# A change to a kernel

A Trainium2 kernel in raw Bass. Each change is traced through the code before it is run; then its result is given, and at the end why.

## The inputs

From the reference program:

~~~python
D_MODEL = 2048
BATCH = 1
SEQ = 256
DEPTH = 1
CTX_LEN = 256
GRID_W = 64
CHUNK = 128
EPS = 1e-6
ADA_CHUNKS = 6
R_HEADS = 8
R_DK = 64
R_DV = 128
R_QK = R_HEADS * R_DK
R_WIDTH = R_HEADS * R_DV
ROPE_BASE = 10000.0
M_HEADS = 4
M_DK = 128
M_DV = 256
M_QK = M_HEADS * M_DK
M_WIDTH = M_HEADS * M_DV
M_CONV = 3
M_N_GATES = 2 * 2 * M_HEADS
P_HEADS = 8
P_NKEYS = 128
P_EXPERTS = P_NKEYS * P_NKEYS
P_DQ = 256
P_TOPK = 16
P_BLOCK = 128
IN_SPLITS = (R_QK, R_QK, R_WIDTH, R_WIDTH, M_QK, M_QK, M_WIDTH, M_WIDTH, M_N_GATES, D_MODEL, D_MODEL)
IN_COLS = 2 * R_QK + 2 * R_WIDTH + 2 * M_QK + 2 * M_WIDTH + M_N_GATES + 2 * D_MODEL
N_MEM = 256
NEG = -1e30
POOL_WINDOWS = (2, 4, 8, 16)
POOL_GROUPS = 4
POOL_GW = D_MODEL // 8
POOL_W = POOL_GROUPS * POOL_GW
SWA_CONFIGS = ((128, 1), (512, 4), (2048, 16))
SWA_GROUPS = 3
SWA_HPG = 4
SWA_HEADS = SWA_GROUPS * SWA_HPG
HEAD_DIM = 128
SWA_QKV = SWA_HEADS * HEAD_DIM
SWA_OUT = SWA_HPG * HEAD_DIM
BLK = 128
GLA_HEADS = 4
def setup_inputs(seed=0):
    out = dict(first_inputs(seed))
    for name, value in second_inputs(seed + 1).items():
        if name != "x":
            out[name + "_2"] = value
    return out
def setup_inputs(seed=0):
    import zlib
    import numpy as np
    out = dict(_drawn_inputs(seed))
    spreads = {}
    factors = {}
    for name, (base, spread) in spreads.items():
        noise = np.random.default_rng([zlib.crc32(name.encode()), seed]).standard_normal(out[name].shape)
        drawn = base * np.exp(spread * noise) if base else spread * noise
        out[name] = jnp.asarray(drawn.astype(out[name].dtype))
    for name, factor in factors.items():
        out[name] = (out[name] * factor).astype(out[name].dtype)
    return out
~~~

## The kernel

This version passes the check below. Parts that the changes do not touch are left out, as marked.

~~~python
from contextlib import ExitStack
import numpy as np
import concourse.bass as bass
from concourse import mybir
F32 = mybir.dt.float32
F32R = mybir.dt.float32r
U32 = mybir.dt.uint32
ALU = mybir.AluOpType
ACT = mybir.ActivationFunctionType
AX = mybir.AxisListType.X
ds = bass.ds
P = 128
T = 256
TB = T // P
# ... lines 15 to 20 left out
R_HEADS, R_DK, R_DV = 8, 64, 128
M_HEADS, M_DK, M_DV = 4, 128, 256
RQ, RK, RV, RG, MQ, MK, MV, MO, MG = 0, 512, 1024, 2048, 3072, 3584, 4096, 5120, 6144
# ... lines 24 to 46 left out
        self.eng, self.sem, self.n, self.moved = eng, sem, 0, 0
# ... lines 48 to 60 left out
    def sem(name):
        held.append(nc.alloc_semaphore(name=name))
        return held[-1]
    return sem
def shape_constants():
# ... lines 66 to 70 left out
    n_ax = R_DK // 4
# ... lines 72 to 74 left out
    rope = np.stack([np.cos(ang), np.sin(ang)], axis=1).reshape(T, -1)
# ... lines 76 to 99 left out
    return {
        "k_ident": np.eye(P, dtype=f), "k_rope": split(rope), "k_rel": split(rel), "k_pos": split(pos),
# ... lines 102 to 145 left out
def phase_opening(nc, e):
    ring, ps, io = e.ring, e.ps, e.io
    with ExitStack() as ctx:
        sem = phase_semaphores(nc, ctx)
        sb = lambda name, shape, dt=F32: ctx.enter_context(nc.sbuf_tensor(name, shape, dt))
        tb_done, cols_out, gates_in, gates_done = sem("tb_done"), sem("cols_out"), sem("gates_in"), sem("gates_done")
        split = e.split
        w_gate = e.lat[:, 0, 0:KB * N_GATES].rearrange("p (k n) -> p k n", n=N_GATES)
# ... lines 154 to 159 left out
        raw, xn = e.cxt[:, :, 0:D], e.lat[:, 1, 0:TB * D].rearrange("p (b d) -> p b d", b=TB)
# ... lines 161 to 170 left out
        stage_rows = e.lat[:, 0, 2 * CG:4 * CG].rearrange("p (h n) -> p h n", h=2)
# ... lines 172 to 189 left out
        bias_of = lambda s, a: e.cols_a[:, a * KB + s * STAGE_K:a * KB + (s + 1) * STAGE_K].rearrange("p (q i) -> p q i", q=2).unsqueeze(3).to_broadcast([P, 2, TILE_K, 2])
# ... lines 191 to 214 left out
        cond_acc = (e.lat[:, 0, LAT_COLS - CG:LAT_COLS], e.lat[:, 1, LAT_COLS - CG:LAT_COLS], e.lat[:, 1, 0:CG], sb("cond_acc", [P, CG])[:])
        ROWS_EACH = ADA2 // SUM_GROUPS
        pick = sb("cond_pick", [P, ROWS_EACH + SUM_M])
        cond_bias, cond_rows = e.lat[:, 0, RG:RG + CG], e.lat[:, 1, RG:RG + CG]
        group_rows = lambda j: slice(SUM_M * j, SUM_M * j + ROWS_EACH)
        bias_zero = sem("cond_bias_zero")
        gate_rows, gates_out, gates_turned = e.lat[0:2 * N_GATES, 0, 0:2 * T], sem("gates_out"), sem("gates_turned")
# ... lines 222 to 271 left out
        def _(act):
# ... lines 273 to 289 left out
            for f in range(PAIRS):
                act.wait_ge(x_turned, f + 1)
                act.activation(e.hT[:, 2 * f:2 * f + 2].rearrange("p k t -> p (k t)"), ps[:, 4 + f % 2], ACT.Copy).then_inc(x_out, 1)
# ... lines 293 to 310 left out
            def columns(c):
# ... lines 312 to 317 left out
                for j in range(width[c]):
# ... lines 319 to 322 left out
                    cols, at = (e.lat[:, j], first) if j < TB else (e.cxt[:, j - TB], at_context)
# ... lines 324 to 328 left out
                    act.activation(dst, src, ACT.Copy).then_inc(cols_out, 1)
# ... lines 330 to 338 left out
            for m in range(TILES):
# ... lines 340 to 343 left out
                if m == 2 * SLOTS:
                    act.wait_ge(gates_in, 16)
                    act.activation(w_gate_hi, w_gate, ACT.Copy).then_inc(gate_hi_ready, 1)
# ... lines 347 to 472 left out
        def _(dve):
# ... lines 474 to 524 left out
            for s in range(STAGES):
# ... lines 526 to 531 left out
                dve.scalar_tensor_tensor(e.scale1[:, here], e.ada[:, KB + s * STAGE_K:KB + (s + 1) * STAGE_K], 1.0,
                                         e.cols_a[:, 96 + s * STAGE_K:96 + (s + 1) * STAGE_K].unsqueeze(2).to_broadcast([P, STAGE_K, 2]),
# ... lines 534 to 568 left out
            step(dve.tensor_tensor(e.gates[:], both[:, :, 0], e.gate_bias[:].unsqueeze(1).to_broadcast([P, 4, N_GATES]), ALU.add))
# ... lines 570 to 583 left out
class WeightSplit:
# ... lines 585 to 592 left out
    def write_hi(self, act, ring, piece, m, halves=(0, 1)):
        slot, turn = piece
        ring.arrived(act, slot, turn)
        for h in halves:
            act.wait_ge(self.free, m * 2 + (h + 1))
            act.activation(self.hi[:, self.place(slot, h)], ring.tile[:, slot, h * self.HALF:(h + 1) * self.HALF], ACT.Copy).then_inc(self.hi_ready, 1)
# ... lines 599 to 646 left out
def phase_first_block(nc, e):
    ring, ps, io, lat, cxt = e.ring, e.ps, e.io, e.lat, e.cxt
    with ExitStack() as ctx:
        sem = phase_semaphores(nc, ctx)
        sb = lambda name, shape, dt=F32: ctx.enter_context(nc.sbuf_tensor(name, shape, dt))
        mix_at = next_place(nc)
        mix = sb("mixer_space", [P, 9216])
        y_split_at = nc.alloc_sbuf_tensor_at("y_split", [P, 2, KB, TB, P], F32R, offset=mix_at)
        split, M0 = e.split, e.split_tiles
        base, w_in = ring.turn, io["w_in"][0]
        G_COLS = ((GR, GR + CG, GR + 2 * CG), (GR + 3 * CG, GM, GM + CG, GM + 2 * CG, GM + 3 * CG))
        COLS = G_COLS[0] + (RG, RG + CG, MO, MO + CG) + G_COLS[1]
        N_COLS, N_OUT = len(COLS), D // CG
        N = N_COLS + 2 * N_OUT
        Y0, W0 = N_COLS, N_COLS + N_OUT
        SLOTS_ALL = N * SLOTS
        gate_r = lambda n: cxt[:, :, n * CG:(n + 1) * CG] if n < 3 else lat[:, :, RQ:RQ + CG]
        col_at = lambda c: MO_LAT + c - MO if MO <= c < MG else c
        gate_m = lambda n: lat[:, :, (RK, MQ, MK, RV)[n]:(RK, MQ, MK, RV)[n] + CG]
        cols_at = [gate_r(0), gate_r(1), gate_r(2)] + [lat[:, :, col_at(c):col_at(c) + CG] for c in COLS[3:7]] + [gate_r(3)] + [gate_m(n) for n in range(N_OUT)]
        cols_fn = [ACT.Sigmoid] * 3 + [ACT.Silu] * 2 + [ACT.Sigmoid] * 7
        GROUPS = N_COLS + 3 * N_OUT
        def group_of(m):
            c, t = divmod(m, SLOTS)
            if c < Y0:
                return c, t, SLOTS
            if c < W0:
                return Y0 + 2 * (c - Y0) + t // 2, t % 2, 2
# ... lines 675 to 681 stand in the diff
        dti = mix[:, 4096:5120].rearrange("p (i s t) -> p i s t", i=2, t=T)
        att = mix[:, 5120:6144].rearrange("p (i s t) -> p i s t", i=2, t=T)
        state = mix[:, 6144:7168].rearrange("p (h e) -> p h e", e=R_DV)
# ... lines 685 to 691 stand in the diff
        by_head = lambda ap, h: ap.rearrange("p b (h e) -> p b h e", h=h)
        sq_of = lambda ap, h: ap.rearrange("p (b h e) -> p b h e", b=TB, h=h)
        J, R, H = 2 * TB, 2 * M_HEADS, M_HEADS
        ew = mix[:, 0:2048].rearrange("p (i j t) -> p i j t", i=2, t=T)
        M = mix[0:R, 2048:2560].rearrange("p (d t) -> p d t", d=2)
        urow, pick = mix[0:R, 2560:3072], mix[0:R, 3072:4096].rearrange("p (r c) -> p r c", c=P)
        causal = mix[:, 4096:5120].rearrange("p (s c) -> p s c", s=TB)
        qT, kT = mix[:, 5120:6144].rearrange("p (h t) -> p h t", t=T), mix[:, 6144:8192].rearrange("p (h t) -> p h t", t=2 * T)
        mz, mu, mw, lf, gsum, us = (mix[:, 8480 + 32 * i:8512 + 32 * i].rearrange("p (j r) -> p j r", j=J) for i in range(6))
        em, den = mix[:, 8672:8688].rearrange("p (b r) -> p b r", b=TB), mix[:, 8688:8692].rearrange("p (b c) -> p b c", b=TB)
        m_stat, mctx = mix[:, 8692:8700].rearrange("p (b h) -> p b h", b=TB), mix[0:R, 8700:8701]
        ltri = mix[:, 8704:9088].rearrange("p (c n) -> p c n", n=P)
        mem_y, m_sq = lat[:, :, RV:RV + 1024], mix[:, 0:2048]
        hs = lambda tb, h: mem_y[:, tb, h * M_DV:(h + 1) * M_DV]
        seq = ((2, 3, 0, 1), (3, 2, 1, 0))
        convs = [(lat, MQ + h * P, h, qT[:, h]) for h in range(H)]
        convs += [(lat, MK + h * P, H + h, kT[:, h, 0:T]) for h in range(H)]
        convs += [(cxt, 1536 + h * P, H + h, kT[:, h, T:2 * T]) for h in range(H)]
        PER_SLOT = 3
        values = lambda j, h: (lat[:, j, MV + h * V_STRIDE:MV + (h + 1) * V_STRIDE] if j < TB else
                               cxt[:, j - TB, 2048 + h * V_STRIDE:2048 + (h + 1) * V_STRIDE])
        value_ones = [cols[:, :, at:at + H * V_STRIDE].rearrange("p b (h e) -> p b h e", e=V_STRIDE)[:, :, :, M_DV] for cols, at in ((lat, MV), (cxt, 2048))]
        max_rows = ps[:, 6:8, V_STRIDE:V_STRIDE + P]
        y_hi, y_lo = y_split_at[:, 0], y_split_at[:, 1]
        y_cols = lambda k: (RG if k < KB // 2 else MO_LAT - KB // 2 * P) + k * P
        m_hi = lambda k: e.hT_hi[:, k].rearrange("p (b t) -> p b t", b=TB)
        m_lo = lambda k: e.lat_split[:, :, y_cols(k):y_cols(k) + P]
        gt1 = lambda n: cxt[:, n, 1536:2048] if n < 2 else lat[:, n - 2, RV + CG:RV + 2 * CG]
        x_again = lambda n: lat[:, :, MV + n * CG:MV + (n + 1) * CG] if n < 2 else cxt[:, :, 2048 + (n - 2) * CG:2048 + (n - 1) * CG]
        prod = mix[:, 8192:9216].rearrange("p (b c) -> p b c", b=TB)
        h2 = e.h2 = nc.alloc_sbuf_tensor_at("h2_tokens", [P, TB, D], F32, offset=mix_at)
        e.h2_at = mix_at
        early_keys, early_shift = (lambda j: cxt[:, j, 0:HP // 2 * P]), (lambda j: lat[:, j, RK:RK + D // 2])
        scale2 = lambda n: lat[:, n // 2, MQ + n % 2 * CG:MQ + (n % 2 + 1) * CG]
        g2 = lambda n: cxt[:, n, 2 * CG:3 * CG] if n < 2 else lat[:, n - 2, RQ:RQ + CG]
# ... lines 727 to 729 left out
        HEAD_AT = [STATE_AT + 3 + h for h in range(R_HEADS)]
# ... lines 731 to 736 left out
        M_GATED = M_NORM + 3
        Y_AT = M_GATED + 1
        columns_at = lambda g: SLOTS * (g + 1) + (3 if g == 0 else 0)
        assert R_GATED[1] < columns_at(7) and Y_AT + FILLS // 2 < SLOTS * Y0
        turn_bank = (X, Y, X, Y, V, U, X, Y)
        m_fill_at = lambda f: SLOTS * (Y0 + f // 2 + 1) + 1
        fill_bank = lambda f: 4 + f % 4
        tables, m_tables, ltri_in, late_in = sem("ret_tables"), sem("m_tables"), sem("ltri_in"), sem("late_in")
        cols_out, out_done = sem("block_cols_out"), sem("block_out_done")
        ls_sems = tuple(sem(f"ls_{n}") for n in ("neg_abs", "exp", "one_plus", "ln"))
        expo_ready, dec_ready, rot_ready, kdec_ready, qdec_ready = sem("expo_ready"), sem("dec_ready"), sem("rot_ready"), sem("kdec_ready"), sem("qdec_ready")
        state_done, state_out, turn_done, turn_out = sem("state_done"), sem("state_out"), sem("turn_done"), sem("turn_out")
        dlog_ready, dexp_ready, att_done, att_ready = sem("dlog_ready"), sem("dexp_ready"), sem("att_done"), sem("att_ready")
        y_done, y_out = sem("ret_y_done"), sem("ret_y_out")
        centred, squared, var_ready, root_ready, normed = sem("hn_centred"), sem("hn_squared"), sem("hn_var"), sem("hn_root"), sem("hn_normed")
        conv_in, conv_ready, silu_out = sem("conv_in"), sem("conv_ready"), sem("silu_out")
        lf_ready, sums_done, u_ready, u_turned = sem("lf_ready"), sem("sums_done"), sem("u_ready"), sem("u_turned")
        max_ready, max_turned, m_ready, em_ready = sem("max_ready"), sem("max_turned"), sem("m_ready"), sem("em_ready")
        ones_ready = sem("value_ones")
        mrow_done, gap_ready, exp_ready = sem("mrow_done"), sem("gap_ready"), sem("exp_ready")
# ... lines 757 to 763 stand in the diff
                return turn_of(w_in[:, COLS[c]:COLS[c] + CG], slice(0, CG))
            if c < W0:
                cols = slice((c - Y0) * CG, (c - Y0 + 1) * CG)
                return [k_tile(io[w][0], s, cols) for w in ("w_ret_out", "w_mlstm_out") for s in range(2)]
            if c < N:
                return turn_of(io["w_out"][0], slice((c - W0) * CG, (c - W0 + 1) * CG))
            return turn_of(io["peer_query"][0], slice(0, CG))
        @block.sync
        def _(sp):
            sp.dma_start(rz, io["ret_decay"][0].rearrange("a h -> (a h)").partition_broadcast(P)).then_inc(tables, 16)
            sp.dma_start(rope, io["k_rope"]).then_inc(tables, 16)
            sp.dma_start(pos, io["k_pos"]).then_inc(tables, 16)
            sp.dma_start(rel, io["k_rel"]).then_inc(tables, 16)
            sp.dma_start(ltri, io["k_ltri"]).then_inc(ltri_in, 16)
            sp.dma_start(e.iota16[:], io["k_iota16"]).then_inc(early_in, 16)
            for c in range(1, N + 1):
                load_tiles(sp, ring, sources(c), base + c)
                if c == (R_NORM + SLOTS) // SLOTS:
                    sp.wait_ge(y_done, R_HEADS)
                    sp.dma_start(pick, io["k_pick"]).then_inc(m_tables, 16)
# ... lines 784 to 789 left out
                if c == W0 + 1:
                    sp.wait_ge(m_turned, FILLS)
                    for n in range(N_OUT):
                        cols = slice(n * CG, (n + 1) * CG)
                        sp.dma_start(scale2(n), e.mod_rows[0, 2 * D:3 * D][cols].partition_broadcast(P)).then_inc(early_in, 16)
                        sp.dma_start(g2(n), io["norm2_g"][0, cols].partition_broadcast(P)).then_inc(early_in, 16)
                    for j in range(2):
                        sp.dma_start(early_keys(j), io["peer_keys"][0].rearrange("h a k d -> k (h a) d")[:, j * HP // 2:(j + 1) * HP // 2]).then_inc(early_in, 16)
                        sp.dma_start(early_shift(j), e.mod_rows[0, D + j * D // 2:D + (j + 1) * D // 2].partition_broadcast(P)).then_inc(early_in, 16)
# ... lines 799 to 803 left out
        def _(pe):
# ... lines 805 to 811 left out
            def dense(m):
# ... lines 813 to 816 left out
                if c == W0:
                    pe.wait_ge(m_lo_out, 2 * (t + 1))
                for h, tb in ((0, 0), (1, 0)) if m >= SLOTS_ALL - LATE else ((0, 0), (0, 1), (1, 0), (1, 1)):
                    at = split.place(t, h)
                    if tb == 0 and h == 0:
                        pe.wait_ge(split.first_ready, M0 + m + 1)
                    elif tb == 0:
                        pe.wait_ge(ring.used, (base + c) * SLOTS + t + 1)
                    if first == 0 and h == 0 and g >= 2:
                        if g - 2 < N_COLS:
                            pe.wait_ge(cols_out, (g - 2) * TB + tb + 1)
                        else:
                            pe.wait_ge(out_done, (g - 2 - N_COLS) * TB + tb + 1)
                    for kk in range(split.HALF):
                        k = t * TILE_K + h * split.HALF + kk
                        hi, lo = lhs(m, k, tb)
                        out, w_hi, w_lo = ps[:, 2 * (g % 2) + tb], split.hi[:, at, kk], split.lo[:, at, kk]
                        begin, end = first == 0 and h == 0 and kk == 0, first == count - 1 and h == 1 and kk == split.HALF - 1
                        pe.matmul(out, hi, w_hi, start=begin, stop=False, skip_group_check=True)
                        pe.matmul(out, hi, w_lo, start=False, stop=False, skip_group_check=True)
                        mm = pe.matmul(out, lo, w_hi, start=False, stop=end, skip_group_check=True)
# ... lines 838 to 843 stand in the diff
                        mm = pe.matmul(ps[:, V + h // 4, (h % 4) * P:(h % 4 + 1) * P], kdec[:, tb, h].rearrange("p a n -> p (a n)"),
                                       cxt[:, tb, 512 + h * R_DV:512 + (h + 1) * R_DV], start=(tb == 0), stop=(tb == TB - 1))
                mm.then_inc(state_done, 1)
            def turn_qk(f):
                if f == 0:
                    pe.wait_ge(rot_ready, 1)
                if f == 4:
                    pe.wait_ge(qdec_ready, 2)
                    pe.wait_ge(state_out, 1)
                if f in (2, 3):
                    pe.wait_ge(turn_out, f - 1)
                if f in (6, 7):
                    pe.wait_ge(turn_out, f - 3)
                for a in range(2):
                    for tb in range(TB):
                        j = 2 * (f % 4) + a
                        src = rotated[:, tb, j * P:(j + 1) * P] if f < 4 else lat[:, tb, MO_LAT + j * P:MO_LAT + (j + 1) * P]
                        tr = pe.transpose(ps[:, turn_bank[f], a * T + tb * P:a * T + (tb + 1) * P], src, e.ident[:])
                tr.then_inc(turn_done, 1)
            def ret_scores(h):
                lo, pair = (h % 2) * R_DK, h // 2
# ... lines 865 to 868 left out
                for s in range(TB):
                    mm = pe.matmul(ps[:, X + h % 2, s * T:(s + 1) * T], turned[lo:lo + R_DK, 2 + pair // 2, pair % 2, s * P:(s + 1) * P],
                                   turned[lo:lo + R_DK, pair // 2, pair % 2, :], start=True, stop=True)
                mm.then_inc(att_done, 1)
            def ret_out(h):
# ... lines 874 to 876 left out
                for tb in range(TB):
                    out = ps[:, V + h % 2, tb * P:(tb + 1) * P]
                    for s in range(TB):
                        pe.matmul(out, att[:, h % 2, s, tb * P:(tb + 1) * P], lat[:, s, RV + h * R_DV:RV + (h + 1) * R_DV],
# ... lines 881 to 883 left out
            def gate_sums():
                pe.wait_ge(ltri_in, 16)
                pe.wait_ge(lf_ready, 1)
                pe.wait_ge(y_out, R_HEADS - 1)
                for d in range(2):
                    for at, j in enumerate(seq[d]):
                        out = ps[:, V, j * R + d * H:j * R + (d + 1) * H]
# ... lines 891 to 894 left out
            def turn_u():
                pe.wait_ge(u_ready, 1)
                pe.wait_ge(y_out, R_HEADS)
                for j in range(J):
                    tr = pe.transpose(ps[0:R, U, j * P:(j + 1) * P], us[:, j], e.ident[:])
                tr.then_inc(u_turned, 1)
            def turn_max():
                pe.wait_ge(max_ready, 1)
                for d in range(2):
                    for tb in range(TB):
                        at = 64 + (d * TB + tb) * R
                        tr = pe.transpose(ps[:, V, at:at + R], M[:, d, tb * P:(tb + 1) * P], e.ident[0:R, 0:R])
                tr.then_inc(max_turned, 1)
            def conv_turn(i):
                if i == 0:
                    pe.wait_ge(att_ready, R_HEADS)
# ... lines 911 to 913 left out
                for tb in range(TB):
                    at = i % PER_SLOT % 2 * T + tb * P
                    tr = pe.transpose(ps[:, X + i % PER_SLOT // 2, at:at + P], src[:, tb, col:col + P], e.ident[:])
# ... lines 917 to 927 left out
            def scores(h):
# ... lines 929 to 932 left out
                for j in range(J):
                    mm = pe.matmul(ps[:, X + j // 2, (j % 2) * T:(j % 2 + 1) * T], kT[:, h, j * P:(j + 1) * P], qT[:, h], start=True, stop=True)
                mm.then_inc(qk_done, 1)
            def numerator(n):
# ... lines 937 to 943 left out
                for tb in range(TB):
                    blocks = [j for j in range(J) if j >= TB or j == tb or (j > tb) == (d == 1)]
                    for i, j in enumerate(blocks):
                        begin, end = i == 0, i == len(blocks) - 1
                        weight = ew[:, n % 2, j, tb * P:(tb + 1) * P]
                        mm = pe.matmul(ps[:, V + tb, 0:V_STRIDE], weight, values(j, h), start=begin, stop=end, skip_group_check=True)
                mm.then_inc(num_done, 1)
            def turn_y(f):
# ... lines 952 to 955 left out
                for a in range(2):
                    for tb in range(TB):
                        k = 2 * f + a
                        tr = pe.transpose(ps[:, fill_bank(f), a * T + tb * P:a * T + (tb + 1) * P], lat[:, tb, y_cols(k):y_cols(k) + P], e.ident[:])
# ... lines 960 to 969 left out
            for m in range(SLOTS_ALL):
# ... lines 971 to 975 left out
                for h in range(R_HEADS):
                    if m == HEAD_AT[h] + 1:
                        ret_out(h)
                for h in range(R_HEADS):
# ... lines 980 to 1006 left out
        def _(act):
# ... lines 1008 to 1021 left out
                act.wait_ge(centred, use)
                act.activation(sq, y, ACT.Square).then_inc(squared, 1)
            def root(use, stat):
                act.wait_ge(var_ready, use)
                act.activation(stat, stat, ACT.Sqrt).then_inc(root_ready, 1)
            def copy_hi(f, turned_sem, at, out_sem):
                act.wait_ge(turned_sem, f + 1)
                for a in range(2):
                    x = act.activation(at(2 * f + a), ps[:, fill_bank(f), a * T:(a + 1) * T].rearrange("p (b t) -> p b t", b=TB), ACT.Copy)
                x.then_inc(out_sem, 1)
            def token_squares(n):
                if n == 0:
                    act.wait_ge(m_lo_out, FILLS)
                for tb in range(TB):
                    act.wait_ge(out_done, (2 * N_OUT + n) * TB + tb + 1)
                    act.activation(ps[:, 4 + tb], e.x[:, tb, n * CG:(n + 1) * CG], ACT.Square, accum_out=e.ss2[:, tb, n:n + 1])
            for m in range(SLOTS_ALL):
                if m + 1 < SLOTS_ALL:
                    split.write_hi(act, ring, ((m + 1) % SLOTS, base + (m + 1) // SLOTS), M0 + m + 1)
                for g in range(N_COLS):
                    if m == columns_at(g):
# ... lines 1043 to 1048 stand in the diff
                for f in range(8):
                    if m == TURN_AT[f]:
                        act.wait_ge(turn_done, f + 1)
                        act.activation(turned[:, f].rearrange("p a t -> p (a t)"), ps[:, turn_bank[f]], ACT.Copy,
                                       scale=R_DK ** -0.5 if f in (2, 3) else 1.0).then_inc(turn_out, 1)
                if m == STATE_AT + 1:
                    act.wait_ge(state_done, 1)
                    act.activation(state, ps[:, V:V + 2].rearrange("p b (h e) -> p (b h) e", e=R_DV), ACT.Copy).then_inc(state_out, 1)
                for h in range(R_HEADS):
                    if m == HEAD_AT[h] + 1:
                        act.wait_ge(y_done, h + 1)
                        act.activation(ret_y[:, :, h * R_DV:(h + 1) * R_DV], ps[:, V + h % 2, 0:T].rearrange("p (b e) -> p b e", b=TB),
                                       ACT.Copy).then_inc(y_out, 1)
                for h in range(R_HEADS):
                    if m == HEAD_AT[h] - 1:
                        act.wait_ge(dlog_ready, h + 1)
                        act.activation(dti[:, h % 2], dti[:, h % 2], ACT.Exp).then_inc(dexp_ready, 1)
                if m == LF_AT:
                    log_sigmoid_on_scalar(act, ls_sems, 2, mu, mw, lf)
                if m == R_NORM:
                    square(1, by_head(ret_y, R_HEADS), sq_of(r_sq, R_HEADS))
# ... lines 1070 to 1076 left out
                    act.wait_ge(m_ready, 1)
                    act.activation(em, em, ACT.Exp).then_inc(em_ready, 1)
                for n in range(R):
                    if m == T0 + n:
                        act.wait_ge(gap_ready, n + 1)
                        act.activation(ew[:, n % 2], ew[:, n % 2], ACT.Exp, scale=-1.0).then_inc(exp_ready, 1)
                if m == M_NORM:
                    square(2, by_head(mem_y, M_HEADS), sq_of(m_sq, M_HEADS))
                if m == M_NORM + 1:
                    root(2, m_stat)
                for f in range(FILLS):
                    if m == Y_AT + f // 2:
                        copy_hi(f, y_turned, lambda k: y_hi[:, k], y_hi_out)
                    if m == m_fill_at(f):
                        copy_hi(f, m_turned, m_hi, m_hi_out)
                for n in range(N_OUT - 1):
                    if m == tiles_at_end[Y0 + 2 * N_OUT + n] + 1:
                        token_squares(n)
            act.activation(ps[:, 6, 0:1], e.ident[:, 0:1], ACT.Sqrt)
        @block.vector
        def _(dve):
# ... lines 1098 to 1105 stand in the diff
                step(dve.tensor_tensor(o[:, :, :, 1], t2, cos, ALU.mult))
                step(dve.tensor_tensor(rotary_tmp, t1, sin, ALU.mult))
                dve.tensor_tensor(o[:, :, :, 1], o[:, :, :, 1], rotary_tmp, ALU.add).then_inc(rot_ready, 1)
            def decayed_keys():
                dve.wait_ge(dec_ready, 1)
                for d in range(2):
                    dve.scalar_tensor_tensor(kdec[:, :, :, d], cxt[:, :, 0:R_HEADS * R_DK].rearrange("p b (h n) -> p b h n", h=R_HEADS),
                                             R_DK ** -0.5, dec[:, d].unsqueeze(3).to_broadcast([P, TB, R_HEADS, R_DK]),
                                             ALU.mult, ALU.mult).then_inc(kdec_ready, 1)
            def decayed_queries():
                dve.wait_ge(rot_ready, 1)
                for d in range(2):
                    dve.tensor_tensor(qdec[:, :, :, d], rotated[:, :, 0:R_HEADS * R_DK].rearrange("p b (h n) -> p b h n", h=R_HEADS),
                                      dec[:, 2 + d].unsqueeze(3).to_broadcast([P, TB, R_HEADS, R_DK]), ALU.mult).then_inc(qdec_ready, 1)
            def decay_logs(h):
                if h == 0:
                    dve.wait_ge(state_done, 1)
                if h >= 2:
                    dve.wait_ge(att_ready, h - 1)
                step(dve.tensor_scalar(dti[:, h % 2], rel[:, :, 0:T], lg[:, h:h + 1], None, ALU.mult))
                dve.scalar_tensor_tensor(dti[:, h % 2], rel[:, :, T:2 * T], lg[:, R_HEADS + h:R_HEADS + h + 1], dti[:, h % 2],
                                         ALU.mult, ALU.add).then_inc(dlog_ready, 1)
            def weigh_ret(h):
# ... lines 1129 to 1137 left out
                dve.tensor_tensor(att[:, h % 2], ps[:, X + h % 2].rearrange("p (s t) -> p s t", s=TB), dti[:, h % 2],
                                  ALU.mult).then_inc(att_ready, 1)
            def centre(y, stat, width):
                step(dve.tensor_reduce(stat, y, AX, ALU.add))
                step(dve.tensor_scalar(stat, stat, 1.0 / width, None, ALU.mult))
                dve.tensor_tensor(y, y, stat.unsqueeze(3).to_broadcast(list(y.shape)), ALU.subtract).then_inc(centred, 1)
# ... lines 1144 to 1147 left out
            def normalise(use, y, stat):
                dve.wait_ge(root_ready, use)
                step(dve.reciprocal(stat, stat))
                step(dve.tensor_tensor(y, y, stat.unsqueeze(3).to_broadcast(list(y.shape)), ALU.mult))
# ... lines 1152 to 1157 left out
            def gate_sums():
# ... lines 1159 to 1161 left out
                step(dve.tensor_copy(gsum, ps[:, V, 0:J * R].rearrange("p (j r) -> p j r", j=J)))
                dve.tensor_tensor(by_dir(us), gates[:, :, :, 0], by_dir(gsum), ALU.subtract).then_inc(u_ready, 1)
            def running_max():
                dve.wait_ge(u_turned, 1)
                dve.wait_ge(y_done, R_HEADS)
                step(dve.tensor_copy(urow, ps[0:R, U]))
# ... lines 1168 to 1172 left out
            def floors():
                dve.wait_ge(max_turned, 1)
                for d in range(2):
                    for tb in range(TB):
                        at = (d * TB + tb) * R + d * H
                        step(dve.tensor_tensor(em[:, tb, d * H:(d + 1) * H], gsum[:, tb, d * H:(d + 1) * H], ps[:, V, 64 + at:64 + at + H], ALU.add))
                dve.tensor_scalar(em, em, -1.0, 85.0, ALU.mult, ALU.min).then_inc(m_ready, 1)
            def conv(i):
                _, _, r, dst = convs[i]
                dve.wait_ge(conv_in, (i // PER_SLOT + 1) * PER_SLOT)
                if i == 0:
                    dve.wait_ge(y_done, R_HEADS)
                at = i % PER_SLOT % 2 * T
                x = ps[:, X + i % PER_SLOT // 2, at:at + T]
# ... lines 1187 to 1199 left out
            def weigh(n):
# ... lines 1201 to 1207 left out
                dve.scalar_tensor_tensor(flat, ps[:, X:X + 2].rearrange("p b n -> p (b n)"), M_DK ** -0.5, flat, ALU.mult, ALU.mult).then_inc(weighed, 1)
            def divide(n):
# ... lines 1210 to 1213 left out
                raw = ps[:, V:V + TB, M_DV]
# ... lines 1215 to 1217 left out
                for tb in range(TB):
                    num, rec, out = ps[:, V + tb, 0:M_DV], den[:, 1, tb:tb + 1], hs(tb, h)
# ... lines 1220 to 1252 left out
            def scales():
                dve.wait_ge(early_in, 13 * 16)
# ... lines 1255 to 1258 left out
            dve.wait_ge(tables, 64)
            log_sigmoid_on_vector(dve, step, ls_sems, 1, rz, ru, rw, lg)
            wide = [P, 2, TB, R_HEADS]
            for d in range(2):
                x = dve.tensor_tensor(dec.rearrange("p (k d) b h -> p d k b h", d=2)[:, d],
                                      lg[:, d * R_HEADS:(d + 1) * R_HEADS].unsqueeze(1).unsqueeze(1).to_broadcast(wide),
                                      pos[:, :, 0:4].rearrange("p b (k d) -> p d k b", d=2)[:, d].unsqueeze(3).to_broadcast(wide), ALU.mult)
# ... lines 1266 to 1269 left out
            for m in range(SLOTS_ALL):
                for h in range(R_HEADS):
                    if m == HEAD_AT[h]:
                        weigh_ret(h)
                for h in range(R_HEADS):
# ... lines 1275 to 1287 left out
                if m == R_NORM:
                    dve.wait_ge(y_out, R_HEADS)
                    centre(by_head(ret_y, R_HEADS), r_stat, R_DV)
                if m == R_NORM + 1:
                    variance(1, sq_of(r_sq, R_HEADS), r_stat, R_DV)
                if m == R_NORM + 2:
                    normalise(1, by_head(ret_y, R_HEADS), r_stat)
                for i in range(2):
                    if m == R_GATED[i]:
                        dve.wait_ge(cols_out, (3 + i + 1) * TB)
                        gate = lat[:, :, RG + i * CG:RG + (i + 1) * CG]
# ... lines 1299 to 1315 left out
                if m == M_GATED:
                    dve.wait_ge(cols_out, 7 * TB)
                    dve.wait_ge(normed, 2)
                    gate = lat[:, :, MO_LAT:MO_LAT + 2 * CG]
# ... lines 1320 to 1367 left out
def phase_peer(nc, e):
    ring, ps, io, TOP = e.ring, e.ps, e.io, PEER_TOP
    with ExitStack() as ctx:
        sem = phase_semaphores(nc, ctx)
        sb = lambda name, shape, dt=F32: ctx.enter_context(nc.sbuf_tensor(name, shape, dt))
# ... lines 1373 to 1416 left out
        shift2 = lambda f: e.lat[:, f // 2, RK + f % 2 * CG:RK + (f % 2 + 1) * CG]
# ... lines 1418 to 1465 left out
        def _(sp):
# ... lines 1467 to 1481 left out
            for i, src in enumerate((io["final_g"], e.mod_rows[0, 3 * D:4 * D], io["g_pre_2"][0])):
                sp.dma_start(row(i), src.unsqueeze(0)).then_inc(rows_in, 16)
# ... lines 1484 to 1530 left out
        def _(pe):
# ... lines 1532 to 1640 left out
            for G in range(GROUPS):
# ... lines 1642 to 1686 left out
                for i in range(3):
                    if G == ROW_AT[i]:
# ... lines 1689 to 1693 left out
                        for b in range(FILLS_X):
                            mm = pe.matmul(ps[:, b], e.ident[32 * i:32 * i + 1, 32 * i:32 * i + 1].to_broadcast([1, P]), part(row(i), b), start=True, stop=True)
# ... lines 1696 to 1710 left out
        def _(act):
            step = e.act_step
            def copy_query(u):
# ... lines 1714 to 1721 left out
                act.activation(qT[:, u % 2, cols], ps[:, u % 2, cols], ACT.Copy).then_inc(q_out, 1)
            def copy_score(u):
# ... lines 1724 to 1726 left out
                act.activation(scores[:, i].rearrange("p b k -> p (b k)")[:, cols], ps[:, 2 + u % 2, cols], ACT.Copy).then_inc(s_out, 1)
            def copy_keys(n, f):
                act.wait_ge(turned, n + 1)
                act.activation(keysT[:, 4 * f:4 * f + 4].rearrange("p a k -> p (a k)"), ps[:, 4 + n % 2], ACT.Copy).then_inc(turned_out, 1)
            def copy_h2(n, tb, g):
                act.wait_ge(turned, n + 1)
                act.activation(e.hT[:, 4 * g:4 * g + 4, tb * P:(tb + 1) * P], ps[:, 4 + n % 2].rearrange("p (a t) -> p a t", a=4),
                               ACT.Copy).then_inc(turned_out, 1)
# ... lines 1735 to 1738 left out
            def copy_hi(tb, f):
# ... lines 1740 to 1742 left out
                if tb == 0 and f < EARLY:
                    act.activation(e.hT[:, 4 * f:4 * f + 4, P:2 * P], turned_xn, ACT.Copy).then_inc(full_out, 1)
                act.activation(e.hT_hi[:, 4 * f:4 * f + 4, tb * P:(tb + 1) * P], turned_xn, ACT.Copy).then_inc(hi_out, 1)
# ... lines 1746 to 1767 left out
            for G in range(GROUPS):
# ... lines 1769 to 1777 left out
                act.activation(share[:, first:first + 1], gelu[:, first:first + 1], ACT.Copy, scale=weight[:, first:first + 1]).then_inc(share_ready, 1)
                if G == GROUPS - 1:
                    act.wait_ge(share_ready, G + 1)
                    act.activation(diag[:, 2], e.ident[:], ACT.Copy, scale=share[:, first:first + 1]).then_inc(diag_ready, 1)
                    act.wait_ge(dot_done, first + 2)
                    step(act.activation(gelu[:, first + 1:first + 2], dots[:, first + 1:first + 2], ACT.Gelu))
                step(act.activation(share[:, first + 1:first + 2], gelu[:, first + 1:first + 2], ACT.Copy, scale=weight[:, first + 1:first + 2]))
                if G >= 2:
                    act.wait_ge(odd_added, G - 1)
                act.activation(diag[:, G % 2], e.ident[:], ACT.Copy, scale=share[:, first + 1:first + 2]).then_inc(diag_ready, 1)
# ... lines 1788 to 1797 left out
                for i in range(3):
                    if G == ROW_AT[i]:
# ... lines 1800 to 1802 left out
                        act.activation(spread[i], square_out, ACT.Copy).then_inc(rows_out, 1)
# ... lines 1804 to 1822 left out
                if 0 <= G - MEM_SCALE < TB:
                    j = G - MEM_SCALE
                    act.wait_ge(mem_inverse, 1)
                    act.activation(mem[j], mem[j], ACT.Copy, scale=mem_rstd[:, j:j + 1]).then_inc(mem_normed, 1)
                if 0 <= G - (MEM_TURN + 1) < KB // 2:
                    f = G - (MEM_TURN + 1)
                    act.wait_ge(mem_turned, f + 1)
                    act.activation(memT[:, 2 * f], ps[:, f % 2, 0:T], ACT.Copy, scale=e.cols_b[:, 72 + 2 * f:73 + 2 * f])
                    act.activation(memT[:, 2 * f + 1], ps[:, f % 2, T:2 * T], ACT.Copy, scale=e.cols_b[:, 73 + 2 * f:74 + 2 * f]).then_inc(mem_turned_out, 1)
                for n in range(N_KV):
                    if G == KV + (n + 1) * SLOTS * TB + 1:
                        act.wait_ge(kv_tb_done, n + 1)
                        act.wait_ge(ring.used, used_after((N + n + 1) * SLOTS, base))
                        for tb in range(TB):
                            act.activation(e.kv[:, tb, n * CG:(n + 1) * CG], ps[:, 2 * n + tb], ACT.Copy).then_inc(kv_out, 1)
# ... lines 1838 to 1858 left out
        def _(dve):
# ... lines 1860 to 1867 left out
            def pair_list(r):
                wide = [P, TOP, TOP]
                step(dve.tensor_tensor(pairs[:], top_now[:, 0].unsqueeze(2).to_broadcast(wide), top_now[:, 1].unsqueeze(1).to_broadcast(wide), ALU.add))
                top16(dve, step, pairs[:].rearrange("p i j -> p (i j)"), left[:], best, best_at)
                dve.tensor_tensor(weight[:, r * R_PICKS:(r + 1) * R_PICKS], best[:], best[:, 0:1].to_broadcast([P, TOP]), ALU.subtract).then_inc(shifted, 1)
# ... lines 1873 to 1881 left out
            def first_pick_numbers():
# ... lines 1883 to 1885 left out
                step(dve.tensor_tensor(sums.rearrange("p (i j) -> p i j", j=FIRST), top_now[:, 0, few].unsqueeze(2).to_broadcast(wide),
                                       top_now[:, 1, few].unsqueeze(1).to_broadcast(wide), ALU.add))
# ... lines 1888 to 1892 left out
                for a in range(2):
                    step(dve.tensor_tensor(ones, iota16[:, few].unsqueeze(1).to_broadcast(wide), half_f[:, a, few].unsqueeze(2).to_broadcast(wide), ALU.is_equal))
                    step(dve.tensor_tensor(ones, ones, top_key[:, a, few].unsqueeze(1).to_broadcast(wide), ALU.mult))
# ... lines 1896 to 1898 left out
            def pick_numbers(r):
# ... lines 1900 to 1904 left out
                for a in range(2):
                    step(dve.tensor_tensor(hot[:], iota16[:].unsqueeze(1).to_broadcast(wide), half_f[:, a].unsqueeze(2).to_broadcast(wide), ALU.is_equal))
                    step(dve.tensor_tensor(hot[:], hot[:], top_key[:, a].unsqueeze(1).to_broadcast(wide), ALU.mult))
# ... lines 1908 to 2045 left out
def phase_second_projection(nc, e):
    ring, ps, io, p2 = e.ring, e.ps, e.io, e.p2
    with ExitStack() as ctx:
        sem = phase_semaphores(nc, ctx)
        sb = lambda name, shape, dt=F32: ctx.enter_context(nc.sbuf_tensor(name, shape, dt))
# ... lines 2051 to 2097 left out
        tables, lr_in, gla_in, pool_in = sem("dist_in"), sem("lr_in"), sem("gla_tables"), sem("pool_tables")
# ... lines 2099 to 2113 left out
        def _(sp):
            def load_dist(g):
                sp.dma_start(dist[:], io["k_dist"][:, :, g * T:(g + 1) * T]).then_inc(tables, 16)
# ... lines 2117 to 2146 left out
        def _(pe):
            X, Y, V, U = 4, 5, 6, 7
# ... lines 2149 to 2178 left out
            def turn_qk(n):
# ... lines 2180 to 2182 left out
                for b in range(TB):
                    pe.transpose(ps[:, X, b * P:(b + 1) * P], p2[:, b, q_at(n):q_at(n) + P], e.ident[:])
                for b in range(TB):
                    tr = pe.transpose(ps[:, X, T + b * P:T + (b + 1) * P], key(n, b), e.ident[:])
# ... lines 2187 to 2195 left out
            def turn_ex(n):
                pe.wait_ge(exp_ready, TB * (n + 1))
                for b in range(TB):
                    for tb in range(b if n < NSWA else 0, TB):
                        tr = pe.transpose(ps[:, X, b * T + tb * P:b * T + (tb + 1) * P], sc[:, tb, b * P:(b + 1) * P], e.ident[:])
                tr.then_inc(ex_turned, 1)
            def low_rank():
                pe.wait_ge(lr_lo_ready, 1)
                for k in range(KB):
                    hi, lo = e.hT_hi[:, k], e.hT_lo[:, :, k]
                    pe.matmul(ps[0:16, V, 0:T], w_lr_hi[:, k], hi, start=(k == 0), stop=False)
                    pe.matmul(ps[0:16, V, 0:T], w_lr_lo[:, k], hi, start=False, stop=False)
                    mm = pe.matmul(ps[0:16, V, 0:T], w_lr_hi[:, k], lo, start=False, stop=(k == KB - 1))
                mm.then_inc(lr_done, 1)
            def decay_logits(h):
# ... lines 2211 to 2214 left out
                pe.matmul(ps[:, V, 0:T], w_alpha[:, h * P:(h + 1) * P], e.lrT[:], start=True, stop=True).then_inc(z_done, 1)
            def gla_turn(h):
# ... lines 2217 to 2220 left out
                for a, first in enumerate((CQ, CK)):
                    for tb in range(TB):
                        tr = pe.transpose(ps[:, V, a * T + tb * P:a * T + (tb + 1) * P], p2[:, tb, first + h * P:first + (h + 1) * P], e.ident[:])
                tr.then_inc(gla_turned, 1)
            def gla_scores(h):
# ... lines 2226 to 2228 left out
                for tb in range(TB):
                    tr = pe.transpose(ps[:, U, tb * P:(tb + 1) * P], rest(h)[:, tb * P:(tb + 1) * P], e.ident[:])
                tr.then_inc(kd_turned, 1)
                for tb in range(TB):
                    mm = pe.matmul(ps[:, V, tb * P:(tb + 1) * P], grow(h)[:, tb * P:(tb + 1) * P], shrink(h)[:, tb * P:(tb + 1) * P], start=True, stop=True)
                mm.then_inc(a_done, 1)
            def gla_states(h):
# ... lines 2236 to 2238 left out
                for c in range(NC - 1):
                    lo, out = (c % 2) * C, ps[:, V, DV:2 * DV] if c == 1 else ps[:, U, c // 2 * DV:(c // 2 + 1) * DV]
                    mm = pe.matmul(out, kd_tok(h)[lo:lo + C, c // 2], gla_v(h)[lo:lo + C, c // 2], start=True, stop=True)
                mm.then_inc(kv_done, 1)
            def gla_out(h):
                pe.wait_ge(state_ready, (NC - 1) * (h + 1))
                pe.wait_ge(pad_ready, h + 1)
                for tb in range(TB):
                    out = ps[:, U, tb * DV:(tb + 1) * DV]
# ... lines 2248 to 2252 left out
            def pool_mean(g):
# ... lines 2254 to 2258 left out
                for cb in range(2):
                    at = A_VAL + (2 * g + cb) * P
                    for tb in range(TB):
                        mm = pe.matmul(ps[:, X, cb * T:(cb + 1) * T], p2[:, tb, at:at + P], windows(g, tb), start=(tb == 0), stop=(tb == TB - 1))
# ... lines 2263 to 2305 left out
        def _(act):
            X, Y, U = 4, 5, 7
            def copy_out(n):
                act.wait_ge(o_done, n + 1)
                act.activation(p2[:, :, q_at(n):q_at(n) + P], ps[:, Y, 0:T].rearrange("p (b c) -> p b c", b=TB), ACT.Copy).then_inc(o_out, 1)
            def copy_qk(n):
# ... lines 2312 to 2314 left out
                act.activation(qk[:, 0:T], ps[:, X, 0:T], ACT.Copy, scale=SCALE)
                act.activation(qk[:, T:2 * T], ps[:, X, T:2 * T], ACT.Copy).then_inc(qk_out, 1)
# ... lines 2317 to 2321 left out
            def copy_ex(n):
# ... lines 2323 to 2325 left out
                if n < NSWA:
                    act.activation(exT[:, 0], ps[:, X, 0:T], ACT.Copy)
                    act.activation(exT[:, 1, P:T], ps[:, X, T + P:2 * T], ACT.Copy).then_inc(ex_out, 1)
                else:
                    act.activation(exT[:].rearrange("p s t -> p (s t)"), ps[:, X], ACT.Copy).then_inc(ex_out, 1)
# ... lines 2331 to 2338 left out
            for m in range(SLOTS_ALL):
                if m + 1 > EARLY:
                    split.write_hi(act, ring, ((m + 1) % SLOTS, base + (m + 1) // SLOTS), m + 1)
                if m == 2 * SLOTS + 1:
                    act.wait_ge(lr_in, 16)
                    act.activation(w_lr_hi, w_lr, ACT.Copy).then_inc(lr_hi_ready, 1)
# ... lines 2345 to 2362 left out
                for h in range(H):
# ... lines 2364 to 2374 left out
                    if m == GLA_AT[h] + 1:
                        act.wait_ge(kd_turned, h + 1)
                        act.activation(kd_tok(h), ps[:, U, 0:T].rearrange("p (b n) -> p b n", b=TB), ACT.Copy).then_inc(kd_out, 1)
                    if m == GLA_AT[h] + 3:
                        act.wait_ge(gla_o_done, h + 1)
                        act.activation(gla_v(h), ps[:, U].rearrange("p (b e) -> p b e", b=TB), ACT.Copy)
                        for tb in range(TB):
                            if h + tb:
                                act.wait_ge(gla_squared, TB * h + tb)
                            act.activation(junk, ps[:, U, tb * DV:(tb + 1) * DV], ACT.Square, accum_out=stat[:, h, tb:tb + 1]).then_inc(gla_squared, 1)
# ... lines 2385 to 2389 left out
                for g in range(G):
                    if m == POOL_AT[g]:
# ... lines 2392 to 2395 left out
                        act.activation(pooled_T[:], ps[:, X], ACT.Copy).then_inc(pooled_out, 1)
        @block.vector
        def _(dve):
            step = e.dve_step
            Y, V, U = 5, 6, 7
# ... lines 2401 to 2408 left out
            def scale_scores(n):
# ... lines 2410 to 2412 left out
                if n < NSWA:
                    dve.wait_ge(tables, 16 * (n // PER + 1))
# ... lines 2415 to 2453 left out
            for m in range(SLOTS_ALL):
# ... lines 2455 to 2478 left out
                if m == LR_AT:
                    dve.wait_ge(lr_done, 1)
                    dve.tensor_copy(e.lrT[:], ps[0:16, V, 0:T]).then_inc(lr_out, 1)
                for h in range(H):
                    if m == Z_AT[h]:
# ... lines 2484 to 2486 left out
                        step(dve.tensor_scalar(z, ps[:, V, 0:T], e.cols_b[:, 88 + h:89 + h], None, ALU.add))
# ... lines 2488 to 2491 left out
                    if m == Z_AT[h] + 2:
# ... lines 2493 to 2500 left out
                        last = by_chunk(u)[:, :, C - 1:C].to_broadcast([P, NC, C])
                        dve.tensor_tensor(by_chunk(rest(h)), last, by_chunk(u), ALU.subtract).then_inc(rest_ready, 1)
                    if m == GLA_AT[h]:
                        dve.wait_ge(gla_turned, h + 1)
                        dve.wait_ge(exps, 3 * H)
                        q, k = ps[:, V, 0:T], ps[:, V, T:2 * T]
                        if h >= 1:
                            dve.wait_ge(gla_o_done, h)
                        step(dve.tensor_copy(decay[:].unsqueeze(2), by_chunk(shrink(h))[:, :, C - 1:C]))
# ... lines 2510 to 2515 left out
                    if m == GLA_AT[h] + 1:
                        dve.wait_ge(a_done, h + 1)
                        both = lambda j: clip[:, j].unsqueeze(1).to_broadcast([P, TB, P])
                        step(dve.tensor_tensor(aT(h), ps[:, V, 0:T].rearrange("p (b n) -> p b n", b=TB), both(0), ALU.min))
                        dve.tensor_tensor(aT(h), aT(h), both(1), ALU.max).then_inc(a_ready, 1)
                    if m == GLA_AT[h] + 2:
                        dve.wait_ge(kv_done, h + 1)
                        for c in range(NC - 1):
                            kv = ps[:, V, DV:2 * DV] if c == 1 else ps[:, U, c // 2 * DV:(c // 2 + 1) * DV]
# ... lines 2525 to 2542 left out
                for g in range(G):
                    if m == POOL_AT[g] + 1:
                        dve.wait_ge(mix_done, g + 1)
                        dve.tensor_tensor(p2[:, :, A_VAL + g * W:A_VAL + (g + 1) * W], ps[:, Y].rearrange("p (b n) -> p b n", b=TB),
                                          pool_scale(g).unsqueeze(1).to_broadcast([P, TB, W]), ALU.mult).then_inc(mixed_ready, 1)
# ... lines 2548 to 2559 left out
def phase_second_merge(nc, e):
    ring, ps, io, p2 = e.ring, e.ps, e.io, e.p2
    with ExitStack() as ctx:
        sem = phase_semaphores(nc, ctx)
        sb = lambda name, shape: ctx.enter_context(nc.sbuf_tensor(name, shape, F32))
# ... lines 2565 to 2701 left out
        def _(act):
            def copy_hi(fill):
                act.wait_ge(turned, fill + 1)
                act.activation(hi_of(fill), bank_blocks(e, 6 + fill % 2), ACT.Copy).then_inc(hi_out, 1)
# ... lines 2706 to 2810 left out
def build(nc, io, out):
    with ExitStack() as ctx:
        sb = lambda name, shape, dt=F32: ctx.enter_context(nc.sbuf_tensor(name, shape, dt))
        rounded = lambda name, shape, at: nc.alloc_sbuf_tensor_at(name, shape, F32R, offset=at)
        sem = lambda name: ctx.enter_context(nc.semaphore(name))
        e = Shared()
        e.io, e.out = io, out
        e.ps = ctx.enter_context(nc.psum_tensor("banks", [P, 8, CG], F32))
# ... lines 2819 to 2830 left out
        e.dve_step = Steps(nc.vector, sem("dve_steps"))
# ... lines 2832 to 2839 left out
        with ExitStack() as block1:
            sb1 = lambda name, shape: block1.enter_context(nc.sbuf_tensor(name, shape, F32))
            lat_at = next_place(nc)
            e.lat = sb1("lat_cols", [P, TB, LAT_COLS])
# ... lines 2844 to 2847 left out
            with ExitStack() as proj:
# ... lines 2849 to 2852 left out
                e.chT_lo, e.ch_sum = ([t[:, tb, at:at + T] for tb, at in late] for t in (e.lat_split, e.lat))
# ... lines 2854 to 2882 left out
~~~

## The check

Each version is built for the chip and then run in the instruction-level simulator with its race detector on. The run must end, and the outputs must be finite and agree with the reference within bounds. A version can fail by a data race, a semaphore race, a deadlock, NaN or inf, wrong values, a read of memory that it has not written, or a refusal by the build. The simulator fills memory that was never written with NaN and refuses most reads of bytes that still belong to an earlier tile.

## Change 1, to the kernel above

~~~diff
--- before.py
+++ after.py
@@ -675,7 +675,7 @@
             return Y0 + 2 * N_OUT + c - W0, t, SLOTS
         tiles_at_end = {group_of(m)[0]: m + 1 for m in range(SLOTS_ALL)}
         X, Y, V, U = 4, 5, 6, 7
-        rotated, rotary_tmp = lat[:, :, RG:RG + 1024], mix[:, 0:1024].rearrange("p (b g n) -> p b g n", b=TB, n=32)
+        rotated, rotary_tmp = lat[:, :, RG:RG + 1024], ps[:, X:X + 2].rearrange("p k n -> p (k n)").rearrange("p (b g n) -> p b g n", b=TB, n=32)
         qdec = lat[:, :, MO_LAT:MO_LAT + 1024].rearrange("p b (h a n) -> p b h a n", a=2, n=R_DK)
         turned = mix[:, 0:4096].rearrange("p (f a t) -> p f a t", a=2, t=T)
         kdec = mix[:, 4096:6144].rearrange("p (b h a n) -> p b h a n", b=TB, h=R_HEADS, a=2)
@@ -685,7 +685,7 @@
         rel = mix[:, 7168:8192].rearrange("p (s c) -> p s c", s=TB)
         rope = mix[:, 8192:8320].rearrange("p (b c) -> p b c", b=TB)
         pos = mix[:, 8320:8328].rearrange("p (b c) -> p b c", b=TB)
-        dec = mix[:, 8328:8392].rearrange("p (c b h) -> p c b h", b=TB, h=R_HEADS)
+        rope_bank, dec = ps[:, U, 0:2 * R_DK].rearrange("p (b c) -> p b c", b=TB), ps[:, V, 0:R_DK].rearrange("p (c b h) -> p c b h", b=TB, h=R_HEADS)
         rz, ru, rw, lg = (mix[:, 8392 + 16 * i:8408 + 16 * i] for i in range(4))
         r_stat, r_sq = mix[:, 8456:8472].rearrange("p (b h) -> p b h", b=TB), mix[:, 0:2048]
         ret_y = lat[:, :, RQ:RQ + 1024]
@@ -757,7 +757,7 @@
         qk_done, weighed, num_done, h_ready = sem("qk_done"), sem("weighed"), sem("num_done"), sem("h_ready")
         y_ready, y_turned, y_hi_out, y_lo_out = sem("y_ready"), sem("y_turned"), sem("y_hi_out"), sem("y_lo_out")
         merged, m_turned, m_hi_out, m_lo_out = sem("merged"), sem("m_turned"), sem("m_hi_out"), sem("m_lo_out")
-        early_in = sem("early_in")
+        early_in, rope_out = sem("early_in"), sem("rope_out")
         block = ctx.enter_context(nc.Block())
         def sources(c):
             if c < Y0:
@@ -838,6 +838,7 @@
                     if tb == TB - 1:
                         mm.then_inc(split.free, 1)
             def states():
+                pe.wait_ge(qdec_ready, 2)
                 pe.wait_ge(kdec_ready, 2)
                 for h in range(R_HEADS):
                     for tb in range(TB):
@@ -1043,6 +1044,8 @@
                         columns(g)
                 if m == 0:
                     log_sigmoid_on_scalar(act, ls_sems, 1, ru, rw, lg)
+                    act.wait_ge(tables, 64)
+                    act.activation(rope_bank, rope, ACT.Copy).then_inc(rope_out, 1)
                 if m == 2:
                     act.wait_ge(expo_ready, 1)
                     act.activation(dec, dec, ACT.Exp).then_inc(dec_ready, 1)
@@ -1098,8 +1101,9 @@
             step = e.dve_step
             def rotary():
                 v = lat[:, :, RQ:RQ + 2 * R_HEADS * R_DK].rearrange("p b (h a n) -> p b h a n", a=2, n=32)
-                cos, sin = (rope[:, :, c:c + 32].unsqueeze(2).to_broadcast([P, TB, 2 * R_HEADS, 32]) for c in (0, 32))
+                cos, sin = (rope_bank[:, :, c:c + 32].unsqueeze(2).to_broadcast([P, TB, 2 * R_HEADS, 32]) for c in (0, 32))
                 t1, t2, o = v[:, :, :, 0], v[:, :, :, 1], rotated.rearrange("p b (g a n) -> p b g a n", a=2, n=32)
+                dve.wait_ge(rope_out, 1)
                 step(dve.tensor_tensor(o[:, :, :, 0], t1, cos, ALU.mult))
                 step(dve.tensor_tensor(rotary_tmp, t2, sin, ALU.mult))
                 step(dve.tensor_tensor(o[:, :, :, 0], o[:, :, :, 0], rotary_tmp, ALU.subtract))
~~~

### Trace

1. Hunks in order.
- H1: `rotary_tmp` moves from `mix[:, 0:1024]` to PSUM banks X, Y (4, 5), shape [P, 2, 16, 32].
- H2: new `rope_bank` = bank U (7), columns 0:128; `dec` moves from `mix[:, 8328:8392]` to bank V (6), columns 0:64.
- H3: new semaphore `rope_out`.
- H4: PE `states` waits `qdec_ready` ≥ 2.
- H5: ACT at m == 0 waits `tables` ≥ 64, copies `rope` to `rope_bank`, increments `rope_out`.
- H6: DVE `rotary` takes `cos`, `sin` from `rope_bank` and waits `rope_out` ≥ 1.

2. Shapes. `ps` is `[P, 8, CG]` float32; a bank holds 512 values. Two banks give 1024 = 2·16·32, as before. `rope` is 8320−8192 = 128 columns; `2 * R_DK` = 128. `dec` was 8392−8328 = 64 columns; `R_DK` = 64 = 4·2·8. All three sizes agree, and all PSUM writes are 4-byte.

3. PSUM inputs per DVE instruction. The Trainium skill, "PSUM — Partial Sum Buffer", states that a VectorE instruction may take at most one tensor input from PSUM; given two, the second reads as zeros with no error. Going through `rotary`:
- `tensor_tensor(o[...,0], t1, cos)`: `t1` in `lat` (SBUF), `cos` PSUM. One.
- `tensor_tensor(rotary_tmp, t2, sin)`: `sin` PSUM, output PSUM. One input.
- `tensor_tensor(o[...,0], o[...,0], rotary_tmp)`: one.
- The last three: `t2`/`cos`, `t1`/`sin`, `o`/`rotary_tmp`. One each.
`decayed_keys` pairs `cxt` with `dec`; `decayed_queries` pairs `rotated` with `dec`; the instruction writing `dec` reads `lg` and `pos`, both in `mix`. Every instruction has one PSUM input at most.

4. Who writes `rope_bank` before the read? Four DMAs increment `tables` by 16 (`rz`, `rope`, `pos`, `rel`): 64 means all landed, so the wait has a single meaning. ACT copies and attaches `.then_inc(rope_out, 1)` to the copy itself; DVE waits ≥ 1 before the first `cos` read. One increment, one wait. `log_sigmoid_on_scalar` ahead of it already needs DVE work behind `dve.wait_ge(tables, 64)`, so the new wait adds no cycle.

5. Can PE overwrite bank 7 while `rotary` reads it? `states` writes `ps[:, V + h // 4, ...]`: h = 0..3 bank 6, h = 4..7 bank 7. It now waits `qdec_ready` ≥ 2. `decayed_queries` increments that twice, after `dve.wait_ge(rot_ready, 1)`, and `rot_ready` rides on the last rotary instruction, which follows the `step`-wrapped `sin` reads. Bank 7 is free by then. `turn_qk` reaches U at f = 5, after the f == 4 waits on `qdec_ready` and `state_out`.

6. Bank 6 and `dec`. DVE writes it, ACT waits `expo_ready` ≥ 1 and applies Exp in place, increments `dec_ready`; `decayed_keys` waits on it. `states` overwrites columns 0:128 at h = 0 only after `kdec_ready` ≥ 2 and `qdec_ready` ≥ 2, which cover all four readers (d = 0, 1 in each function). H4 closes that write-after-read. `decayed_queries` holds no `dec_ready` wait of its own; it depends on following `decayed_keys` on DVE. The call order is in left-out lines 1266–1269, and the requirement is unchanged from `dec` in SBUF.

7. Banks 4, 5. PE writes them first in `turn_qk(0)` (bank X) behind `pe.wait_ge(rot_ready, 1)`; f = 1 (bank Y) follows on the same queue. The last reader of `rotary_tmp` is the instruction carrying `rot_ready`. `dense` writes `2 * (g % 2) + tb`: banks 0..3 only. No overlap.

8. Bank conflicts between ACT and DVE. ACT's Exp touches bank 6 while `rotary` touches 4, 5, 7: different banks. ACT's rope copy touches bank 7 while DVE writes `dec` in bank 6: different again. DVE on bank 7 begins after `rope_out`.

9. Does H4 close a cycle? `qdec_ready` needs `rot_ready` (needs `rope_out`, ACT at m = 0) and the `dec` chain (ACT at m = 2). DVE's printed wait on `state_done` sits in `decay_logs(0)`. A cycle arises if DVE issues `decay_logs(0)`, or a ring release PE-dependent on `states`, before `decayed_queries`. Those call sites and `STATE_AT` are left out. `HEAD_AT[0]` = STATE_AT + 3, so the decay-log work sits later than the state step; the printed lines show no cycle.

10. Accumulation bits. Each `states` group opens with `start=(tb == 0)` and finishes both tb before the next h, so leftover `dec` and rope values are overwritten. Transposes into 4, 5 overwrite. Hand-over of banks 4–7 from `phase_opening` happens at the block boundary, in left-out lines.

11. Weighing. No printed line shows a fault. The riskiest new access is PE's `states` write over `dec` in bank 6 and `rope_bank` in bank 7, closed by `pe.wait_ge(qdec_ready, 2)`. Residual risk lies in the unprinted DVE order (step 9) and the phase hand-over. The version is expected to pass.

Verdict before the run: it passes the check (chance of passing: 77 in 100).

### Result

The version passed the check. It also gave the right result on a Trainium2 chip.

## Why change 1 passed

A near version failed with a data race:

~~~text
PsumBankConflict: PSUM bank conflict (core 0): DVE WRITE(banks) and the earlier Activation WRITE(banks) both use PSUM bank 6, partitions 0-31, and nothing orders them: the earlier instruction is Activation instruction #182 and engine DVE is only synchronized with Activation instructions through #181.
Prior Instruction I-6769 : ACT Activation wait:S[ret_tables]>=64 out=[dt.float32@banks_set+3072:[[4096, 128], [1, 128]]] in=[dt.float32@mixer_space_set+8192:[[9216, 128], [1, 128]], 0, 1, 0] func=ActivationFunctionType.Copy  update:S[rope_out]++1
[cut]
~~~

From that version to this one:

~~~diff
--- before.py
+++ after.py
@@ -686,5 +686,5 @@
         rope = mix[:, 8192:8320].rearrange("p (b c) -> p b c", b=TB)
         pos = mix[:, 8320:8328].rearrange("p (b c) -> p b c", b=TB)
-        rope_bank, dec = ps[:, V, 0:2 * R_DK].rearrange("p (b c) -> p b c", b=TB), ps[:, V, 2 * R_DK:3 * R_DK].rearrange("p (c b h) -> p c b h", b=TB, h=R_HEADS)
+        rope_bank, dec = ps[:, U, 0:2 * R_DK].rearrange("p (b c) -> p b c", b=TB), ps[:, V, 0:R_DK].rearrange("p (c b h) -> p c b h", b=TB, h=R_HEADS)
         rz, ru, rw, lg = (mix[:, 8392 + 16 * i:8408 + 16 * i] for i in range(4))
         r_stat, r_sq = mix[:, 8456:8472].rearrange("p (b h) -> p b h", b=TB), mix[:, 0:2048]
~~~

The most fragile place is the pair of early writes into PSUM: ScalarE's new `act.activation(rope_bank, rope, ACT.Copy)` and VectorE's `tensor_tensor` that fills `dec`. Both follow a wait for `tables` ≥ 64, and no printed semaphore orders one against the other: the `dec` write does not wait on `rope_out`. What keeps them apart is the placement line: `rope_bank` in `ps[:, U, ...]`, bank 7, and `dec` in `ps[:, V, ...]`, bank 6.

The near version put both in bank V, at columns 0:128 and 128:192. The message names the earlier access as the ScalarE Copy, I-6769, which writes `banks_set+3072` (6 × 512, bank 6) and increments `rope_out`. The later one is a DVE write to bank 6, cut from the message, likely the `dec` write. DVE was synchronized with ScalarE only through #181, and the copy is #182.

The rule comes from the Trainium skill, "PSUM — Partial Sum Buffer", and the message agrees: two engines in one bank and quadrant at once collide even at disjoint columns, and colliding writes are mostly dropped. The near version on a chip: not run.

TensorE's later overwrite of banks 6 and 7 in `states` is held by `pe.wait_ge(qdec_ready, 2)`; a version without that wait: not run.

The trace in hindsight. Step 8 decided it: the rope copy goes to bank 7 while DVE writes `dec` in bank 6. Step 11 ranked the `states` overwrite as riskiest; the near version shows that the unordered pair of step 8, held only by bank placement, is the place where a run broke. Steps 6, 9 and 10 rested on left-out lines: the DVE call order, `STATE_AT`, and the hand-over from `phase_opening`. The pass settles all three for this check: no cycle, no race reported.

To carry over. When a change moves small tables from SBUF into PSUM, list for each bank which engines touch it and which semaphore orders each pair; disjoint columns of one bank and quadrant do not separate two engines, a different bank does.
